# A change to a kernel

A Trainium2 kernel in raw Bass. Each change is traced through the code before it is run; then its result is given, and at the end why.

## The inputs

From the reference program:

~~~python
D_MODEL = 1024
BATCH = 1
SEQ = 512
DEPTH = 2
N_MEM = 256
EPS = 1e-6
HEAD_DIM = 128
RET_HEADS = D_MODEL // (2 * HEAD_DIM)
RET_DK = HEAD_DIM
RET_DV = HEAD_DIM
RET_CHUNK = 128
ROPE_BASE = 10000.0
HG_HEADS = D_MODEL // (2 * HEAD_DIM)
HG_DK = HEAD_DIM
HG_DV = HEAD_DIM
HG_CHUNK = 64
F_FLOOR = 1e-6
DSA_HEADS = D_MODEL // HEAD_DIM
DSA_HD = HEAD_DIM
DSA_BRANCHES = ((128, 1), (512, 4), (2048, 16))
DSA_BLOCK = 128
REL_BUCKETS = 32
REL_MAX_DIST = 2048
XA_HEADS = 4
XA_HD = D_MODEL // XA_HEADS
D_FF = ((8 * D_MODEL // 3 + 127) // 128) * 128
CONV_W = 3
N_EVEN = (DEPTH + 1) // 2
N_ODD = DEPTH // 2
EV_SIZES = (RET_HEADS * RET_DK, RET_HEADS * RET_DK, RET_HEADS * RET_DV, RET_HEADS * RET_DV,
            HG_HEADS * HG_DK, HG_HEADS * HG_DK, HG_HEADS * HG_DV, HG_HEADS * HG_DV)
EV_IN = sum(EV_SIZES)
EV_OUT = RET_HEADS * RET_DV + HG_HEADS * HG_DV
OD_IN = 3 * DSA_HEADS * DSA_HD
OD_OUT = DSA_HEADS * DSA_HD
HEAD_DIM_2 = 64
D_ATTN = D_MODEL // 2
def setup_inputs(seed=0):
    out = dict(first_inputs(seed))
    for name, value in second_inputs(seed + 1).items():
        if name != "x":
            out[name + "_2"] = value
    return out
def setup_inputs(seed=0):
    import zlib
    import numpy as np
    out = dict(_drawn_inputs(seed))
    spreads = {}
    factors = {'ev_ret_norm_g': 3.48,
     'ev_hg_norm_g': 3.3,
     'od_q_norm_g': 8.0,
     'od_k_norm_g': 8.0,
     'xa_norm_g': 8.0,
     'xa_mem_norm_g': 6.813,
     'xa_q_norm_g': 8.0,
     'xa_k_norm_g': 8.0,
     'ffn_conv_b': 4.454,
     'q_norm_g_2': 21.444,
     'k_norm_g_2': 8.0,
     'norm_ffn_g_2': 3.242,
     'pool_scale_2': 3.101}
    for name, (base, spread) in spreads.items():
        noise = np.random.default_rng([zlib.crc32(name.encode()), seed]).standard_normal(out[name].shape)
        drawn = base * np.exp(spread * noise) if base else spread * noise
        out[name] = jnp.asarray(drawn.astype(out[name].dtype))
    for name, factor in factors.items():
        out[name] = (out[name] * factor).astype(out[name].dtype)
    return out
~~~

## The kernel

This version passes the check below. Parts that the changes do not touch are left out, as marked.

~~~python
import contextlib
import math
import numpy as np
import concourse.bass as bass
from concourse import mybir
F32 = mybir.dt.float32
F32R = mybir.dt.float32r
I32 = mybir.dt.int32
ALU = mybir.AluOpType
ACT = mybir.ActivationFunctionType
AX = mybir.AxisListType
P = 128
S = 512
M = 256
D = 1024
KT = D // P
ST = S // P
# ... lines 18 to 32 left out
for _name, _n in (("mix", KT), ("q", 1), ("k", 1), ("cw", 6), ("ps", KT), ("ffn", KT)):
    P2[_name] = (sum(n for _, n in P2.values()), _n)
P2_N = sum(n for _, n in P2.values())
UNITS_1 = (70, 66)
UNITS_2 = 64
N_UNITS = sum(UNITS_1) + 2 * UNITS_2
# ... lines 39 to 44 stand in the diff
def tables():
    t = np.arange(S, dtype=np.float32)
    half = P // 2
    inv = (1.0 / (np.float32(10000.0) ** (np.arange(half, dtype=np.float32) / half))).astype(np.float32)
    ang = (t[None, :] * inv[:, None]).astype(np.float32).astype(np.float64)
    cos, sin = np.cos(ang), np.sin(ang)
# ... lines 51 to 83 left out
        self.base, self.off = 0, 0
# ... lines 85 to 90 left out
def wait(eng, sem, v):
    if not isinstance(v, int) or v > 0:
        eng.wait_ge(sem, v)
class Counts:
    def __init__(self, eng, chain_sem=None):
        self.eng, self.sem = eng, chain_sem
        self.job = Pos()
# ... lines 98 to 102 left out
        self.bc = Pos()
        self.nrm = Pos()
        self.row = Pos()
        self.lay = Pos()
# ... lines 107 to 113 left out
    def link(self, ins):
        ins.then_inc(self.sem, 1)
        self.chain.off += 1
        self.eng.wait_ge(self.sem, self.chain.v)
    @contextlib.contextmanager
    def repeat(self, n, **per):
        before = {k: (pos.base, pos.off) for k, pos in self.all.items()}
# ... lines 121 to 125 left out
        for k, (base, off) in before.items():
# ... lines 127 to 130 left out
def program(nc, a, out, scratch):
    ctx = contextlib.ExitStack()
    with ctx:
        WS_T = 44
        base = (nc.sbuf_base + 31) // 32 * 32
        ws = ctx.enter_context(nc.sbuf_tensor("ws", [P, WS_T, S], F32))
        assert nc.sbuf_base - base == WS_T * S * 4
        wsr = nc.alloc_sbuf_tensor_at("wsr", [P, WS_T, S], F32R, offset=base)
        def sb(name, shape, dt=F32):
            return ctx.enter_context(nc.sbuf_tensor(name, shape, dt))
        def sem(name):
            return ctx.enter_context(nc.semaphore(name))
# ... lines 143 to 160 left out
        fbc = sb("fbc", [8, 1])
# ... lines 162 to 165 left out
        rsb = sb("rsb", [P, 32])
        gqk = sb("gqk", [P, 6])
# ... lines 168 to 171 left out
        tick = sb("tick", [P, 1])
        G = ctx.enter_context(nc.psum_tensor("G", [P, 4, S], F32))
        psS = ctx.enter_context(nc.psum_tensor("psS", [P, 2, S], F32))
        psT = ctx.enter_context(nc.psum_tensor("psT", [P, 2, S], F32))
# ... lines 176 to 180 left out
        MEMT, MH, ML, KX, MV, XQ, XP, XPT = 0, 4, 8, 12, 16, 20, 28, 32
        OQ, OK, OV, OE, OP, OPT = 0, 8, 16, 24, 32, 36
        FQ, FK, FV, FP, CDEC, FNC, FPT, CX, CB, CC, PX_, PINV, PL = 0, 4, 8, 12, 42, 16, 24, 32, 34, 36, 38, 40, 42
        MG, GATE = 8, 16
# ... lines 185 to 193 left out
        xpt = flat(XPT, 4).rearrange("p (h k q) -> p h k q", h=2, k=2)
        ov = flat(OV, 8).rearrange("p (t c) -> p t c", c=D)
        opt = flat(OPT, 8).rearrange("p (h k q) -> p h k q", h=2, k=4)
        fpt = flat(FPT, 8).rearrange("p (h k q) -> p h k q", h=2, k=4)
# ... lines 198 to 203 left out
        raw_in = [sem("raw_in0"), sem("raw_in1")]
        wh_ready, wl_ready = sem("wh_ready"), sem("wl_ready")
        job_done, job_free, piece_done = sem("job_done"), sem("job_free"), sem("piece_done")
        act_read = sem("act_read")
        sq_ready, sq_used = sem("sq_ready"), sem("sq_used")
        ms_ready, rs_ready = sem("ms_ready"), sem("rs_ready")
        diag_ready, rb_ready = sem("diag_ready"), sem("rb_ready")
        tn_ready, nh_ready, nl_ready = sem("tn_ready"), sem("nh_ready"), sem("nl_ready")
        s_done, mx_ready, p_exp, p_ready = sem("s_done"), sem("mx_ready"), sem("p_exp"), sem("p_ready")
        t_done, pt_ready = sem("t_done"), sem("pt_ready")
        x_in, par_in, table_in = sem("x_in"), sem("par_in"), sem("table_in")
# ... lines 215 to 221 stand in the diff
        f_done, f_act, c_ready = sem("f_done"), sem("f_act"), sem("c_ready")
        ln_in, ln_ready = sem("ln_in"), sem("ln_ready")
        he_in, he_exp, hz_ready, hs_done, hm_ready = (sem("he_in"), sem("he_exp"), sem("hz_ready"),
                                                      sem("hs_done"), sem("hm_ready"))
        b33_in, b33_mask = sem("b33_in"), sem("b33_mask")
        bias_sub, bias_exp, bias_sum, bias_ln, bias_row, bias_out = (
            sem("bias_sub"), sem("bias_exp"), sem("bias_sum"), sem("bias_ln"),
            sem("bias_row"), sem("bias_out"))
        lb_sub, lb_exp = sem("lb_sub"), sem("lb_exp")
        act_y, act_g, ffn_h, ffn_ready = sem("act_y"), sem("act_g"), sem("ffn_h"), sem("ffn_ready")
        pd_ready, pdh_ready, pdl_ready = sem("pd_ready"), sem("pdh_ready"), sem("pdl_ready")
        cv_ready, cvh_ready, cvl_ready = sem("cv_ready"), sem("cvh_ready"), sem("cvl_ready")
        mg_ready, mgh_ready, mgl_ready = sem("mg_ready"), sem("mgh_ready"), sem("mgl_ready")
# ... lines 235 to 244 left out
        LAYER = dict(job=JOBS_2, unit=UNITS_2, sq=12, stat=4, bc=10, row=32, nrm=16, hd=FT // 2, piece=8,
                     lay=1, ar=14, mg=8, mh=4)
        block = ctx.enter_context(nc.Block())
        @block.sync
        def _(sp):
            sp.dma_start(x[:], a["x"]).then_inc(x_in, 16)
            for dst, s_ in ((par1[:], a["par1"]), (parx[:], a["parx"]), (par2[:], a["par2"]), (fb[:], a["fb"]),
                            (causal[:], a["causal"]), (hmask[:], a["hg_masks"])):
                sp.dma_start(dst, s_).then_inc(par_in, 16)
            for j in range(2):
                sp.dma_start(raw[:, j, :], a["units"][j]).then_inc(raw_in[j], 16)
            with sp.Fori(1, (N_UNITS + 2) // 2) as i:
                for j in range(2):
                    sp.wait_ge(wl_ready, i * 2 + (j - 1))
                    sp.dma_start(raw[:, j, :], a["units"][i * 2 + j]).then_inc(raw_in[j], 16)
            sp.wait_ge(job_free, JOBS_ALL + 2)
# ... lines 261 to 263 left out
        def _(pe):
# ... lines 265 to 267 left out
            def take_job():
                pe.wait_ge(job_free, c.job.v + 1)
            def end_job(mm):
                mm.then_inc(job_done, 1)
                c.job.off += 1
            def passes(o, w0, w1, op, k, cols, first, last, swap=False):
                u = c.unit.p
                for n, (w, h) in enumerate(((wH, op[0]), (wH, op[1]), (wL, op[0]))):
                    wt, mv = w[:, u, w0:w1], h[:, k, cols]
                    mm = pe.matmul(o, mv if swap else wt, wt if swap else mv,
                                   start=first and n == 0, stop=last and n == 2)
                return mm
# ... lines 280 to 329 left out
            def spread(w=S, lo=0, hi=P, bank=None):
                pe.wait_ge(diag_ready, c.bc.v + 1)
                pe.matmul(psT[lo:hi, c.bc.p if bank is None else bank, 0:w], ones[:, lo:hi],
                          diag[:, c.bc.p, 0:w], start=True, stop=True).then_inc(rb_ready, 1)
                c.bc.off += 1
            def residual(op, pieces=None, mem=False, operand=None, own_spread=True):
                for jj in range(4):
# ... lines 337 to 352 left out
                    if mem and jj == 1:
                        spread(w=M)
                    if jj:
                        stats("all", jj - 1)
                stats("all", 3)
                if own_spread:
                    spread()
# ... lines 360 to 387 stand in the diff
            pd_op = (wsr[:, PX_:PX_ + 2, :], wsr[:, PL:PL + 2, :])
            cv_op = (wsr[:, CC:CC + 2, :], wsr[:, CB:CB + 2, :])
            at_op = (wsr[:, FQ:FQ + 4, :], wsr[:, FK:FK + 4, :])
            def ffn():
                plain(h_op, operand=normed)
                plain(h_op)
# ... lines 394 to 416 left out
            for l in range(2):
                spread()
                if l == 0:
# ... lines 420 to 427 left out
                    pe.wait_ge(job_free, c.job.v + 2)
                    for s_ in range(18):
                        if s_ < 16:
                            h, jb = s_ // 4, s_ % 4
                            wait(pe, rp_ready, s_ - 1)
# ... lines 433 to 444 left out
                    pe.wait_ge(job_free, c.job.v + 2)
# ... lines 446 to 495 left out
                    residual(h_op, mem=True, operand=normed)
                    c.nrm.off += 8
                else:
                    for j in range(12):
                        if j < 8:
                            plain(h_op, operand=normed if j == 0 else None)
                        else:
# ... lines 503 to 519 stand in the diff
                    residual(h_op, mem=True)
                pe.wait_ge(nl_ready, c.nrm.v + 8)
                c.nrm.off += 8
                for j in range(8):
                    if j < 4:
                        plain(m_op, w=M)
# ... lines 526 to 533 left out
                        stats("pair", j - 1)
                c.nrm.off += 8
                stats("pair", 3)
                def score(r):
                    h, qt = r // ST, r % ST
                    for t in range(2):
# ... lines 540 to 551 stand in the diff
                residual(h_op)
                ffn()
            with c.repeat(2, **LAYER):
                spread()
                for j in range(10):
                    if j in (4, 5):
                        token_major(h_op)
                    else:
# ... lines 560 to 567 stand in the diff
                pe.wait_ge(c_ready, c.lay.v - 2)
                for h in range(8):
                    if h % 2 == 0:
                        take_job()
                    mm = pe.matmul(G[:, c.job.p * 2 + h % 2, :], ident[0:8, h:h + 1].to_broadcast([8, P]),
# ... lines 573 to 592 stand in the diff
                for jj in range(4):
                    take_job()
                    for t in range(2):
                        o = 2 * jj + t
                        mm = passes(G[:, c.job.p * 2 + t, :], (KT + o) * P, (KT + o + 1) * P, pd_op, o // 4,
                                    slice(0, S), True, True)
                    end_job(mm)
# ... lines 600 to 602 left out
                pe.wait_ge(cvl_ready, c.lay.v - 3)
# ... lines 604 to 623 left out
        def _(act):
# ... lines 625 to 633 left out
            def step(read=None, unit=True):
                act.wait_ge(job_done, c.job.v + 1)
                g = G[:, c.job.p * 2:c.job.p * 2 + 2, :]
                if read:
                    read(g)
                c.job.off += 1
                if unit:
                    split(job_done, c.job.v)
# ... lines 642 to 645 left out
            def store(dst, func):
                def read(g):
                    activation(dst, g, func).then_inc(act_read, 1)
                    c.ar.off += 1
                return read
# ... lines 651 to 656 left out
            def residual(pieces=False, mem=None):
# ... lines 658 to 662 left out
                for jj in range(4):
# ... lines 664 to 669 left out
                    act.wait_ge(job_free, c.job.v + 2)
# ... lines 671 to 674 left out
            def attention(rows, nk, probs, exp, copy, out_h, per_job):
                n_out = 0
                def out():
                    nonlocal n_out
                    step(store(out_h(n_out), ACT.Copy), unit=False)
                    n_out += 1
                for s_ in range(rows + LAG):
                    if s_ < rows:
                        act.wait_ge(mx_ready, c.row.v + (s_ + 1))
                        exp(s_).then_inc(p_exp, 1)
                    r = s_ - LAG
# ... lines 686 to 693 stand in the diff
                c.lay.off += 1
            def exp_plain(r, p_):
                return activation(p_, p_, ACT.Exp, bias=mxt[:, r % 4:r % 4 + 1], accum_out=den[:, r % 4:r % 4 + 1])
            def copy_rows(pt, n):
                def copy(r):
                    h, qt = r // ST, r % ST
# ... lines 700 to 703 left out
            def ffn(l):
                def pair_step(i):
                    act.wait_ge(job_done, c.job.v + 1)
                    g = G[:, c.job.p * 2:c.job.p * 2 + 2, :]
                    if l is not None:
                        for t in range(2):
                            ins = activation(sq[:, 0, t, :], g[:, t, :], ACT.Identity,
                                             bias=col1(l, "cb", i * 2 + t) if isinstance(i, int) else
                                             par1[:, l, bass.ds(i * 2 + (P1["cb"][0] + t), 1)],
                                             scale=par1[:, l, bass.ds(i * 2 + (P1["cw"][0] + 2 * FT + t), 1)])
                        ins.then_inc(act_y, 1)
                        act.wait_ge(job_free, c.job.v + 3)
# ... lines 716 to 720 left out
                    act.wait_ge(job_free, c.job.v + 3)
# ... lines 722 to 749 left out
            for l in range(2):
                if l == 0:
# ... lines 752 to 781 left out
                    for m in range(2):
                        c.job.off += 1
                        act.wait_ge(job_free, c.job.v + 2)
# ... lines 785 to 815 left out
            with c.repeat(2, chain=2, **LAYER):
                heads(h_tiles)
                act.dma_start(ws[:, PINV:PINV + 2, :], a["pool_inv"].rearrange("p (a b) -> p a b", b=S))\
                    .then_inc(pinv_in, 16)
                for j in range(10):
                    step(square if j < 4 else None)
                act.wait_ge(f_done, c.lay.v - 2)
                act.wait_ge(job_free, c.job.v + 2)
                ft = lambda n: ws[0:8, FNC + n, :]
                c.link(activation(ft(0), psT[0:8, 0, :], ACT.Abs, bias=fbc[:, 0:1]))
                c.link(activation(ft(1), ft(0), ACT.Exp, scale=-1.0))
                activation(ft(2), ft(1), ACT.Ln, bias=1.0).then_inc(f_act, 1)
                for n in range(4):
                    step(unit=False)
                probs = lambda r: ws[:, FP + r % 4, 0:(r % ST + 1) * P]
                attention(32, None, probs, lambda r: exp_plain(r, probs(r)),
                          copy_rows(fpt, lambda r: r % ST + 1), lambda m: wsr[:, FQ + 2 * m:FQ + 2 * m + 2, :], 4)
                act.wait_ge(pd_ready, c.lay.v - 3)
# ... lines 834 to 837 left out
                def gates(second):
                    for jj in range(4):
                        def read(g):
                            if second:
                                act.wait_ge(job_free, c.job.v - 1)
# ... lines 843 to 846 left out
                act.wait_ge(cv_ready, c.lay.v - 3)
# ... lines 848 to 862 left out
        def _(dve):
# ... lines 864 to 871 left out
            def step(read=None, unit=True, act_too=False):
                dve.wait_ge(job_done, c.job.v + 1)
                if act_too:
                    dve.wait_ge(act_read, c.ar.v + 1)
                    c.ar.off += 1
                g = G[:, c.job.p * 2:c.job.p * 2 + 2, :]
                if read:
                    read(g)
                else:
                    dve.wait_ge(job_free, c.job.v + 2)
                    V.memset(tick[:], 0.0).then_inc(job_free, 1)
                c.job.off += 1
                if unit:
                    split()
            def store(dst, form=lambda g: g, mul=None):
                def read(g):
                    if mul is None:
                        V.tensor_copy(dst, form(g)).then_inc(job_free, 1)
                    else:
                        V.tensor_scalar(dst, form(g), mul, None, ALU.mult).then_inc(job_free, 1)
                return read
            quarters = lambda g: g.rearrange("p a (b c) -> p (a b) c", c=256)
            def squared(m, read):
                def both(g):
                    dve.wait_ge(sq_ready, c.sq.v + (m + 1))
                    read(g)
                return both
            def rstd(pairs, cols, count):
                c.sq.off += pairs
                dve.wait_ge(sq_used, c.sq.v)
                V.tensor_scalar(ms[:, 0:cols], st[:, 0:cols], 1.0 / count, EPS, ALU.mult, ALU.add).then_inc(ms_ready, 1)
                c.stat.off += 1
                dve.wait_ge(rs_ready, c.stat.v)
            def diagonal(cols):
                wait(dve, rb_ready, c.bc.v - 1)
                for tt, col in enumerate(cols):
                    ins = V.tensor_scalar(diag[:, c.bc.p, tt * P:tt * P + P], ident[:], rsb[:, col:col + 1], None, ALU.mult)
                ins.then_inc(diag_ready, 1)
                c.bc.off += 1
            def norm(src, gain, w=S):
                dve.wait_ge(rb_ready, c.bc.v)
                bank = (c.bc.off - 1) % 2
# ... lines 914 to 922 left out
            def residual(pieces=False, mem=None):
                for jj in range(4):
# ... lines 925 to 927 left out
                    def add(g):
                        V.tensor_tensor(x[:, 2 * jj:2 * jj + 2, :], x[:, 2 * jj:2 * jj + 2, :], g, ALU.add)\
                            .then_inc(job_free, 1)
# ... lines 931 to 936 left out
            def attention(rows, probs, row, out_h, out_l, per_job):
                n_out = 0
                def out():
                    nonlocal n_out
                    def tail(g):
                        V.tensor_tensor(out_l(n_out), g, out_h(n_out).bitcast(F32), ALU.subtract).then_inc(job_free, 1)
                    step(tail, unit=False, act_too=True)
                    n_out += 1
                for s_ in range(rows + 2):
                    if s_ < rows:
                        dve.wait_ge(s_done, c.row.v + (s_ + 1))
                        row(s_)
                    r = s_ - 1
                    if 0 <= r < rows:
# ... lines 951 to 958 stand in the diff
                c.lay.off += 1
            def row_max(r, src):
                return V.tensor_reduce(mxt[:, r % 4:r % 4 + 1], src, AX.X, ALU.max, negate=True)
            def ffn(l):
                def pair_step(i):
                    dve.wait_ge(job_done, c.job.v + 1)
                    g = G[:, c.job.p * 2:c.job.p * 2 + 2, :]
                    if l is not None:
                        dve.wait_ge(act_y, c.hd.v + 1)
                        for tap, lag in ((1, 1), (0, 2)):
                            for t in range(2):
                                w = par1[:, l, bass.ds(i * 2 + (P1["cw"][0] + tap * FT + t), 1)]
                                ins = V.scalar_tensor_tensor(sq[:, 0, t, lag:S], g[:, t, 0:S - lag], w,
# ... lines 972 to 974 left out
                        ins.then_inc(job_free, 1)
                    else:
                        dve.wait_ge(act_g, c.hd.v + 1)
                        dve.wait_ge(job_free, c.job.v + 2)
                        V.memset(tick[:], 0.0).then_inc(job_free, 1)
# ... lines 980 to 985 left out
                    V.tensor_tensor(sq[:, 1], sq[:, 0], g, ALU.mult).then_inc(job_free, 1)
# ... lines 987 to 993 left out
            dve.sem_inc(job_free, 2)
# ... lines 995 to 1000 left out
            def bias_rows():
                def whole(g):
                    V.tensor_copy(bb[:, 0:2, 0:S], g[0:8]).then_inc(job_free, 1)
                def rest(g):
                    V.tensor_copy(bb[:, 2, 0:S], g[0:8, 0, :])
                    V.tensor_copy(bb[:, :, S:E_W], g[0:8, 1, 0:3 * P].rearrange("p (b w) -> p b w", b=3))\
                        .then_inc(job_free, 1)
                step(whole, unit=False)
                step(rest, unit=False)
                dve.wait_ge(job_free, c.job.v + 2)
# ... lines 1011 to 1025 left out
            def bias_sums():
                dve.wait_ge(bias_exp, 1)
                c.link(V.tensor_tensor(bs, bb[:, 0, :], bb[:, 1, :], ALU.add))
                V.tensor_tensor(bs, bs, bb[:, 2, :], ALU.add).then_inc(bias_sum, 1)
# ... lines 1030 to 1036 left out
                V.tensor_tensor(bs, bs, bm, ALU.add).then_inc(bias_row, 1)
# ... lines 1038 to 1043 left out
            for l in range(2):
                if l == 0:
                    dve.wait_ge(table_in, 32)
                    dve.wait_ge(nl_ready, c.nrm.v)
                    def rotary(dst):
                        def read(g):
# ... lines 1050 to 1052 left out
                            ins = V.tensor_tensor(tn[p1], g[p0], rot_s[p0].unsqueeze(1).to_broadcast([64, 2, S]), ALU.mult)
# ... lines 1054 to 1057 left out
                    def forget(jj):
                        def read(g):
                            f2, k2 = ws[:, CUM + 2 * jj:CUM + 2 * jj + 2, :], ws[:, KEY + 2 * jj:KEY + 2 * jj + 2, :]
                            for t in range(2):
                                h = 2 * jj + t
                                ins = V.tensor_scalar(f2[:, t, :], f2[:, t, :], oml[:, h:h + 1], lb[:, h:h + 1],
# ... lines 1064 to 1090 left out
                    V.memset(tick[:], 0.0).then_inc(ln_in, 1)
                    n_out = 0
                    for s_ in range(17):
                        if s_ < 16:
                            h, jb = s_ // 4, s_ % 4
                            w = S - jb * P
                            dve.wait_ge(rs_done, s_ + 1)
# ... lines 1098 to 1102 left out
                    for h in range(4):
                        dve.wait_ge(mean_done, h + 1)
                        V.scalar_tensor_tensor(ws[:, XC + h, :], psS[:, h % 2, :], -1.0 / P, ws[:, OS + h, :],
                                               ALU.mult, ALU.add).then_inc(xc_ready, 1)
                    def head_norm(src, gain, gate):
                        rstd(2, 16, P)
                        first = c.bc.off
                        diagonal(range(4))
                        for h in range(4):
                            if h < 3:
                                diagonal(range(4 * h + 4, 4 * h + 8))
                            dve.wait_ge(rb_ready, c.bc.v - (1 if h < 3 else 0))
# ... lines 1115 to 1128 left out
                    def mask(lev):
                        for h in range(4):
# ... lines 1131 to 1134 left out
                            if lev == 0:
                                ins = V.tensor_tensor(d, b, hmask[:, 0:1, :].to_broadcast([P, 4, P]), ALU.mult)
                            elif lev < 6:
                                ins = V.copy_predicated(d, hmask[:, lev:lev + 1, :].bitcast(I32).to_broadcast([P, 4, P]), b)
                            elif lev == 6:
                                ins = V.tensor_copy(hsx1[:, h], b[:, 0:2, :])
                            else:
                                ins = V.tensor_copy(ws[:, SX2 + h, :], psS[:, n % 2, :])
                            ins.then_inc(hm_ready, 1)
                    for lev in range(8):
# ... lines 1145 to 1150 left out
                        if lev == 0:
                            v = cum.rearrange("p (n l) -> p n l", l=4)
                            ins = V.tensor_tensor(flat(ZB, 4).rearrange("p (n l) -> p n l", l=4), v,
                                                  v[:, :, 0:1].to_broadcast([P, 512, 4]), ALU.subtract)
                        else:
# ... lines 1156 to 1159 left out
                            if half < HG_CHUNK:
                                ins = V.tensor_tensor(z1, c1, end, ALU.subtract)
                            else:
                                ins = V.tensor_copy(z1, c1)
                        ins.then_inc(he_in, 1)
# ... lines 1165 to 1170 left out
                        if lev == 0:
                            V.tensor_tensor(flat(ZA, 4), flat(ZA, 4), key, ALU.mult)
                            ins = V.tensor_tensor(flat(ZB, 4), flat(ZB, 4), gq, ALU.mult)
                        else:
                            V.tensor_tensor(z0, z0, blocks(key, half)[0], ALU.mult)
                            ins = V.tensor_tensor(z1, z1, blocks(gq, half)[1], ALU.mult)
                        ins.then_inc(hz_ready, 1)
                    mask(7)
                    for m in range(2):
                        step(store(ws[:, OS2 + 2 * m:OS2 + 2 * m + 2, :]), unit=False)
                    head_norm(OS2, lambda h: colx("hg", h), GG)
# ... lines 1182 to 1203 stand in the diff
                        h, qt = r // ST, r % ST
                        c.link(V.scalar_tensor_tensor(probs(r), psS[:, r % 2, 0:(qt + 1) * P], rsq[:, r:r + 1],
                                                      ws[:, OE + h, (3 - qt) * P:S], ALU.mult, ALU.add))
                        row_max(r, probs(r)).then_inc(mx_ready, 1)
                    attention(32, probs, row, lambda m: hH[:, 2 * m:2 * m + 2, :], lambda m: hL[:, 2 * m:2 * m + 2, :], 2)
                residual(mem=l)
# ... lines 1210 to 1217 left out
                first = c.bc.off
                diagonal((0, 1))
                for j in range(4):
                    if j < 3:
                        diagonal((2 * j + 2, 2 * j + 3))
                    def queries(g):
                        for t in range(2):
                            ins = V.tensor_scalar(ws[:, XQ + 2 * j + t, :], g[:, t, :],
                                                  gqk[:, 1 + 2 * l + t:2 + 2 * l + t], None, ALU.mult)
                        ins.then_inc(job_free, 1)
                    step(squared(j, queries))
                    dve.wait_ge(rb_ready, c.bc.v - (1 if j < 3 else 0))
                    ins = V.tensor_tensor(kx[:, 2 * j:2 * j + 2, :], kx[:, 2 * j:2 * j + 2, :],
                                          psT[:, (first + j) % 2, 0:M].unsqueeze(1).to_broadcast([P, 2, M]), ALU.mult)
                ins.then_inc(kv_ready, 1)
                rstd(4, 16, 256)
                xprobs = lambda r: ws[:, XP + r % 4, 0:M]
                def row(r):
# ... lines 1236 to 1240 left out
                norm_x(lambda k: col1(l, "ffn", k))
                ffn(l)
                if l == 0:
                    norm_x(lambda k: col1(1, "mix", k))
            with c.repeat(2, chain=CHAIN_2, **LAYER) as l:
                c.link(V.tensor_copy(pc[:], par2[:, bass.ds(l, 1), :].rearrange("p a b -> p (a b)")))
# ... lines 1247 to 1263 stand in the diff
                c.link(V.tensor_scalar(ft(3), psT[0:8, 0, :], fbc[:, 0:1], 0.0, ALU.add, ALU.min))
                c.link(V.tensor_tensor(ft(3), ft(3), ft(2), ALU.subtract))
                V.tensor_tensor_scan(ws[0:8, CDEC, :], ones[0:8, 0:1].to_broadcast([8, S]), ft(3), 0.0,
# ... lines 1267 to 1282 stand in the diff
                    n = (qt + 1) * P
                    col = ((h // 2) * 4 + qt) * 2 + h % 2
                    c.link(V.scalar_tensor_tensor(probs(r), psS[:, r % 2, 0:n], rsq[:, col:col + 1],
                                                  ws[:, FNC + h, 0:n], ALU.mult, ALU.add))
                    own = ws[:, FP + r % 4, qt * P:n]
                    c.link(V.tensor_tensor(own, own, causal[:], ALU.add))
# ... lines 1289 to 1291 left out
                for jj in range(4):
                    def pools(g):
                        for t in range(2):
                            ins = V.tensor_scalar(ws[:, MG + 2 * jj + t, :], g[:, t, :], col2("ps", 2 * jj + t), None, ALU.mult)
                        ins.then_inc(job_free, 1)
                    step(pools, unit=jj == 3)
                for jj in range(4):
                    def gated(g):
                        o = ws[:, MG + 2 * jj:MG + 2 * jj + 2, :]
                        V.tensor_tensor(o, o, ws[:, GATE + 2 * jj:GATE + 2 * jj + 2, :], ALU.mult).then_inc(job_free, 1)
                    if jj == 0:
                        dve.wait_ge(job_free, c.job.v + 2)
# ... lines 1304 to 1306 left out
                for tap, lag in ((2, 0), (1, 1), (0, 2)):
                    for t in range(2):
                        w = col2("cw", tap * 2 + t)
                        if lag == 0:
                            ins = V.tensor_scalar(y[:, t, :], z[:, t, :], w, None, ALU.mult)
                        else:
                            ins = V.scalar_tensor_tensor(y[:, t, lag:S], z[:, t, 0:S - lag], w, y[:, t, lag:S],
# ... lines 1314 to 1318 left out
                dve.wait_ge(cvh_ready, c.lay.v - 3)
                V.tensor_tensor(wsr[:, CB:CB + 2, :], y, wsr[:, CC:CC + 2, :].bitcast(F32), ALU.subtract)\
                    .then_inc(cvl_ready, 1)
                def branch(unit):
                    for jj in range(4):
                        def gated(g):
                            dve.wait_ge(mg_ready, c.mg.v + 1)
                            V.tensor_tensor(sq[:, c.mg.p], ws[:, GATE + 2 * jj:GATE + 2 * jj + 2, :], g, ALU.mult)\
                                .then_inc(job_free, 1)
# ... lines 1328 to 1338 left out
        def _(pool):
# ... lines 1340 to 1349 left out
            def rstd(dst, cols):
                pool.wait_ge(ms_ready, c.stat.v + 1)
                W.tensor_tensor(dst[:, 0:cols], ms[:, 0:cols], neghalf[:].to_broadcast([P, cols]), ALU.pow)\
                    .then_inc(rs_ready, 1)
                c.stat.off += 1
# ... lines 1355 to 1369 left out
                    c.hd.off += 1
            norm()
            for l in range(2):
                if l == 0:
                    for m in range(2):
# ... lines 1375 to 1382 stand in the diff
                rstd(rsq, 16)
                norm()
                ffn()
                if l == 0:
                    norm()
            c.job.off = sum(JOBS_1)
            c.lay.off = 3
# ... lines 1390 to 1397 stand in the diff
                u, pa, pb = ws[:, PX_:PX_ + 2, :], sq[:, 0], sq[:, 1]
                for src, dst, lag in ((u, pa, 1), (pa, pb, 2), (pb[:, 1:2, :], pa[:, 1:2, :], 4),
                                      (pa[:, 1:2, :], pb[:, 1:2, :], 8)):
                    n = src.shape[1]
                    c.link(W.tensor_tensor(dst[:, :, 0:lag], src[:, :, 0:lag],
                                           ones[:, 0:lag].unsqueeze(1).to_broadcast([P, n, lag]), ALU.mult))
                    c.link(W.tensor_tensor(dst[:, :, lag:S], src[:, :, lag:S], src[:, :, 0:S - lag], ALU.add))
# ... lines 1405 to 1409 left out
                pool.wait_ge(pdh_ready, c.lay.v - 2)
# ... lines 1411 to 1416 left out
                def merge(last):
                    for jj in range(4):
                        pool.wait_ge(job_free, c.job.v + 3)
                        o = ws[:, MG + 2 * jj:MG + 2 * jj + 2, :]
                        W.tensor_tensor(o, o, sq[:, c.mg.p], ALU.add).then_inc(mg_ready, 1)
# ... lines 1422 to 1441 left out
def _units(w, width=256):
    return [_unit(w, 0, w.shape[0] // P, c, c + width) for c in range(0, w.shape[1], width)]
def _out_units(w):
    return [_unit(w, k0, k1, c, c + 256) for c in range(0, D, 256) for k0, k1 in ((0, 8), (8, 16), (16, 22))]
def _in_units(w):
    half = w.shape[1] // 2
    return [u for c in range(0, half, 256) for u in (_unit(w, 0, KT, c, c + 256), _unit(w, 0, KT, half + c, half + c + 256))]
def kernel(**inputs):
    import concourse.bacc as bacc
    from concourse.bass_utils import run_bass_kernel_spmd as run
# ... lines 1452 to 1464 stand in the diff
            both[64 * (g % 2):64 * (g % 2) + 64, D + 256 * g:D + 256 * g + 256] = i["pool_w_2"][l, g]
        units.append(both)
        gates = w[:, 2568:]
        units += _units(gates[:, 2 * D:]) + _units(gates[:, D:2 * D])
        units += _units(i["w_conv_out_2"][l], D)
        units += _units(gates[:, 0:D]) + _units(i["w_attn_out_2"][l], 512)
# ... lines 1471 to 1495 left out
~~~

## The check

Each version is built for the chip and then run in the instruction-level simulator with its race detector on. The run must end, and the outputs must be finite and agree with the reference within bounds. A version can fail by a data race, a semaphore race, a deadlock, NaN or inf, wrong values, a read of memory that it has not written, or a refusal by the build. The simulator fills memory that was never written with NaN and refuses most reads of bytes that still belong to an earlier tile.

## Change 1, to the kernel above

~~~diff
--- before.py
+++ after.py
@@ -39,6 +39,7 @@
 JOBS_1 = (72, 66)
 JOBS_2 = 70
 LAG = 3
+PV_LAG = 5
 HG_CHUNK = 64
 E_W = 640
 CHAIN_2, CHAIN_P = 103, 12
@@ -215,7 +216,7 @@
         mem_in, e_in, pinv_in = sem("mem_in"), sem("e_in"), sem("pinv_in")
         consts = sem("consts")
         dve_chain, act_chain, pool_chain = sem("dve_chain"), sem("act_chain"), sem("pool_chain")
-        kv_ready = sem("kv_ready")
+        kv_ready, keys_ready = sem("kv_ready"), sem("keys_ready")
         out_done = sem("out_done")
         rs_done, rp_ready = sem("rs_done"), sem("rp_ready")
         mean_done, xc_ready = sem("mean_done"), sem("xc_ready")
@@ -360,28 +361,26 @@
             def attention(rows, nk, probs, score, pv, per_job, scores_read):
                 pe.wait_ge(kv_ready, c.lay.v + 1)
                 pe.wait_ge(ms_ready, c.stat.v)
-                def head(h):
-                    pe.wait_ge(pt_ready, c.row.v + (h + 1) * ST)
-                    if h % per_job == 0:
-                        take_job()
-                    mm = pv(h)
-                    if h % per_job == per_job - 1:
-                        end_job(mm)
-                for s_ in range(rows + LAG):
+                for s_ in range(rows + PV_LAG):
                     if s_ < rows:
                         wait(pe, scores_read, c.row.v + (s_ - 1))
                         score(s_).then_inc(s_done, 1)
                     r = s_ - LAG
-                    if r >= 0:
+                    if 0 <= r < rows:
                         pe.wait_ge(p_ready, c.row.v + (r + 1))
                         wait(pe, pt_ready, c.row.v + (r - 1))
                         for kt in range(nk(r)):
                             mm = pe.transpose(psT[:, r % 2, kt * P:kt * P + P], probs(r)[:, kt * P:kt * P + P],
                                               ident[:])
                         mm.then_inc(t_done, 1)
-                        if r % ST == 0 and r >= ST:
-                            head(r // ST - 1)
-                head(rows // ST - 1)
+                    r = s_ - PV_LAG
+                    if r >= 0:
+                        pe.wait_ge(pt_ready, c.row.v + (r + 1))
+                        if r % (ST * per_job) == 0:
+                            take_job()
+                        mm = pv(r // ST, r % ST)
+                        if r % (ST * per_job) == ST * per_job - 1:
+                            end_job(mm)
                 c.row.off += rows
                 c.lay.off += 1
             h_op, m_op, a_op = (hH, hL), (mH, mL), (aH, aL)
@@ -503,17 +502,18 @@
                             token_major(h_op)
                         if 1 <= j <= 8:
                             stats("tile", (j - 1) % 4)
+                        if 5 <= j <= 8:
+                            spread()
+                            spread()
                     c.nrm.off += 8
-                    for h in range(8):
-                        spread()
                     def score(r):
                         h, qt = r // ST, r % ST
                         return pe.matmul(psS[:, r % 2, 0:(qt + 1) * P], ws[:, OQ + h, qt * P:qt * P + P],
                                          ws[:, OK + h, 0:(qt + 1) * P], start=True, stop=True)
-                    def pv(h):
-                        for kt in range(ST):
-                            mm = pe.matmul(G[:, c.job.p * 2 + h % 2, kt * P:S], ov[:, kt, h * P:h * P + P],
-                                           opt[:, h % 2, kt, kt * P:S], start=(kt == 0), stop=(kt == ST - 1))
+                    def pv(h, qt):
+                        for kt in range(qt + 1):
+                            mm = pe.matmul(G[:, c.job.p * 2 + h % 2, qt * P:qt * P + P], ov[:, kt, h * P:h * P + P],
+                                           opt[:, h % 2, kt, qt * P:qt * P + P], start=(kt == 0), stop=(kt == qt))
                         return mm
                     attention(32, lambda r: r % ST + 1, lambda r: ws[:, OP + r % 4, :], score, pv, 2, mx_ready)
                     pe.wait_ge(job_free, c.job.v + 2)
@@ -540,12 +540,12 @@
                         mm = pe.matmul(psS[:, r % 2, 0:M], ws[:, XQ + 2 * h + t, qt * P:qt * P + P],
                                        kx[:, 2 * h + t, :], start=(t == 0), stop=(t == 1))
                     return mm
-                def pv(h):
+                def pv(h, qt):
                     for t in range(2):
                         for kt in range(2):
-                            mm = pe.matmul(G[:, c.job.p * 2 + t, :],
+                            mm = pe.matmul(G[:, c.job.p * 2 + t, qt * P:qt * P + P],
                                            xv[:, kt, h * 256 + t * P:h * 256 + t * P + P],
-                                           xpt[:, h % 2, kt, :], start=(kt == 0), stop=(kt == 1))
+                                           xpt[:, h % 2, kt, qt * P:qt * P + P], start=(kt == 0), stop=(kt == 1))
                     return mm
                 attention(16, lambda r: 2, lambda r: ws[:, XP + r % 4, 0:M], score, pv, 1, p_exp)
                 pe.wait_ge(job_free, c.job.v + 2)
@@ -560,8 +560,12 @@
                         plain(h_op, operand=normed if j == 0 else None)
                     if 1 <= j <= 4:
                         stats("half", (j - 1) % 2, npairs=2)
+                    if 5 <= j <= 8:
+                        for b in range(2):
+                            spread(lo=64 * b, hi=64 * b + 64, bank=j % 2)
                 c.nrm.off += 8
                 take_unit()
+                pe.wait_ge(job_free, c.job.v + 1)
                 for k in range(KT):
                     mm = passes(psT[:, 0, :], k * P, k * P + P, h_op, k, slice(0, S), k == 0, k == KT - 1)
                 mm.then_inc(f_done, 1)
@@ -573,20 +577,18 @@
                                    ws[0:8, CDEC, :], start=True, stop=True)
                     if h % 2 == 1:
                         end_job(mm)
-                for b in range(8):
-                    spread(lo=64 * (b % 2), hi=64 * (b % 2) + 64, bank=(b // 2) % 2)
                 def score(r):
                     h, qt = r // ST, r % ST
                     lo = 64 * (h % 2)
                     return pe.matmul(psS[:, r % 2, 0:(qt + 1) * P],
                                      ws[lo:lo + 64, FQ + h // 2, qt * P:qt * P + P],
                                      ws[lo:lo + 64, FK + h // 2, 0:(qt + 1) * P], start=True, stop=True)
-                def pv(h):
+                def pv(h, qt):
                     lo = 64 * (h % 2)
-                    for kt in range(ST):
-                        mm = pe.matmul(G[lo:lo + 64, c.job.p * 2 + (h // 2) % 2, kt * P:S],
-                                       ws[:, FV + kt, h * 64:h * 64 + 64], fpt[:, h % 2, kt, kt * P:S],
-                                       start=(kt == 0), stop=(kt == ST - 1))
+                    for kt in range(qt + 1):
+                        mm = pe.matmul(G[lo:lo + 64, c.job.p * 2 + (h // 2) % 2, qt * P:qt * P + P],
+                                       ws[:, FV + kt, h * 64:h * 64 + 64], fpt[:, h % 2, kt, qt * P:qt * P + P],
+                                       start=(kt == 0), stop=(kt == qt))
                     return mm
                 attention(32, lambda r: r % ST + 1, lambda r: ws[:, FP + r % 4, :], score, pv, 4, mx_ready)
                 pe.wait_ge(pdl_ready, c.lay.v - 3)
@@ -686,8 +688,8 @@
                     if r >= 0:
                         act.wait_ge(t_done, c.row.v + (r + 1))
                         copy(r).then_inc(pt_ready, 1)
-                    h = (s_ - LAG - 1) // ST - 1
-                    if s_ % ST == (LAG + 1) % ST and h >= 0 and h % per_job == per_job - 1:
+                    h = (s_ - PV_LAG) // ST - 1
+                    if (s_ - PV_LAG) % ST == 0 and h >= 0 and h % per_job == per_job - 1:
                         out()
                 out()
                 c.row.off += rows
@@ -951,8 +953,8 @@
                         dve.wait_ge(p_exp, c.row.v + (r + 1))
                         c.link(V.reciprocal(rden[:, r % 4:r % 4 + 1], den[:, r % 4:r % 4 + 1]))
                         V.tensor_scalar(probs(r), probs(r), rden[:, r % 4:r % 4 + 1], None, ALU.mult).then_inc(p_ready, 1)
-                    h = (s_ - LAG - 1) // ST - 1
-                    if s_ % ST == (LAG + 1) % ST and h >= 0 and h % per_job == per_job - 1:
+                    h = (s_ - PV_LAG) // ST - 1
+                    if (s_ - PV_LAG) % ST == 0 and h >= 0 and h % per_job == per_job - 1:
                         out()
                 out()
                 c.row.off += rows
@@ -1182,22 +1184,29 @@
                 else:
                     for j in range(12):
                         if j < 4:
-                            step(squared(j, store(ws[:, OQ + 2 * j:OQ + 2 * j + 2, :], mul=gqk[:, 0:1])))
+                            step(squared(j, store(ws[:, OK + 2 * j:OK + 2 * j + 2, :])))
                         elif j < 8:
                             if j == 4:
                                 rstd(4, 32, P)
-                            step(squared(j - 4, store(ws[:, OK + 2 * (j - 4):OK + 2 * (j - 4) + 2, :])))
+                                first = c.bc.off
+                                diagonal(range(4))
+                                diagonal(range(4, 8))
+                            step(squared(j - 4, store(ws[:, OQ + 2 * (j - 4):OQ + 2 * (j - 4) + 2, :], mul=gqk[:, 0:1])))
                         else:
                             step(store(ov[:, :, (j - 8) * 256:(j - 8) * 256 + 256], quarters))
+                        if 5 <= j <= 8:
+                            dve.wait_ge(rb_ready, c.bc.v)
+                            for h in (2 * j - 10, 2 * j - 9):
+                                ins = V.tensor_tensor(ws[:, OK + h, :], ws[:, OK + h, :], psT[:, (first + h) % 2, :], ALU.mult)
+                            if j < 8:
+                                for h in (2 * j - 8, 2 * j - 7):
+                                    diagonal(range(4 * h, 4 * h + 4))
+                            else:
+                                ins.then_inc(keys_ready, 1)
                     rstd(4, 32, P)
-                    first = c.bc.off
-                    diagonal(range(4))
-                    for h in range(8):
-                        if h < 7:
-                            diagonal(range(4 * h + 4, 4 * h + 8))
-                        dve.wait_ge(rb_ready, c.bc.v - (1 if h < 7 else 0))
-                        ins = V.tensor_tensor(ws[:, OK + h, :], ws[:, OK + h, :], psT[:, (first + h) % 2, :], ALU.mult)
-                    ins.then_inc(kv_ready, 1)
+                    dve.wait_ge(keys_ready, 1)
+                    dve.wait_ge(job_free, c.job.v + 2)
+                    V.memset(tick[:], 0.0).then_inc(kv_ready, 1)
                     dve.wait_ge(e_in, 16)
                     probs = lambda r: ws[:, OP + r % 4, 0:(r % ST + 1) * P]
                     def row(r):
@@ -1247,17 +1256,28 @@
                 V.tensor_copy(fbc[:], fb[:, bass.ds(l, 1)])
                 V.tensor_scalar(gqk[:, 5:6], col2("q", 0), col2("k", 0), 64 ** -0.5, ALU.mult, ALU.mult)
                 norm_x(lambda k: col2("mix", k))
+                k_cols = lambda b: [((b // 2) * 4 + tt) * 2 + b % 2 for tt in range(4)]
                 for j in range(10):
                     if j < 2:
-                        step(squared(j, store(ws[:, FQ + 2 * j:FQ + 2 * j + 2, :], mul=gqk[:, 5:6])))
+                        step(squared(j, store(ws[:, FK + 2 * j:FK + 2 * j + 2, :])))
                     elif j < 4:
                         if j == 2:
                             rstd(2, 32, 64)
-                        step(squared(j - 2, store(ws[:, FK + 2 * (j - 2):FK + 2 * (j - 2) + 2, :])))
+                            diagonal(k_cols(0))
+                            diagonal(k_cols(1))
+                        step(squared(j - 2, store(ws[:, FQ + 2 * (j - 2):FQ + 2 * (j - 2) + 2, :], mul=gqk[:, 5:6])))
                     elif j < 6:
                         step(store(ws[:, FV:FV + 4, (j - 4) * 256:(j - 4) * 256 + 256], quarters))
                     else:
                         step(store(ws[:, CX + 2 * (j - 6):CX + 2 * (j - 6) + 2, :]))
+                    if 5 <= j <= 8:
+                        dve.wait_ge(rb_ready, c.bc.v)
+                        ins = V.tensor_tensor(ws[:, FK + j - 5, :], ws[:, FK + j - 5, :], psT[:, j % 2, :], ALU.mult)
+                        if j < 8:
+                            diagonal(k_cols(2 * j - 8))
+                            diagonal(k_cols(2 * j - 7))
+                        else:
+                            ins.then_inc(keys_ready, 1)
                 rstd(2, 32, 64)
                 ft = lambda n: ws[0:8, FNC + n, :]
                 dve.wait_ge(f_act, c.lay.v - 2)
@@ -1267,16 +1287,9 @@
                                      ALU.mult, ALU.add).then_inc(c_ready, 1)
                 for m in range(4):
                     step(store(ws[:, FNC + 2 * m:FNC + 2 * m + 2, :], mul=-1.0), unit=False)
-                k_cols = lambda b: [((b // 2) * 4 + tt) * 2 + b % 2 for tt in range(4)]
-                diagonal(k_cols(0))
-                diagonal(k_cols(1))
-                for t in range(4):
-                    if t < 3:
-                        diagonal(k_cols(2 * t + 2))
-                        diagonal(k_cols(2 * t + 3))
-                    dve.wait_ge(rb_ready, c.bc.v - (2 if t < 3 else 0))
-                    ins = V.tensor_tensor(ws[:, FK + t, :], ws[:, FK + t, :], psT[:, t % 2, :], ALU.mult)
-                ins.then_inc(kv_ready, 1)
+                dve.wait_ge(job_free, c.job.v + 2)
+                dve.wait_ge(keys_ready, c.lay.v - 1)
+                V.memset(tick[:], 0.0).then_inc(kv_ready, 1)
                 probs = lambda r: ws[:, FP + r % 4, 0:(r % ST + 1) * P]
                 def row(r):
                     h, qt = r // ST, r % ST
@@ -1375,8 +1388,8 @@
                         rstd(rsb, 16)
                         tails(h_h[4 * m:4 * m + 4], h_l[4 * m:4 * m + 4])
                 else:
+                    rstd(rsb, 32)
                     rstd(rsq, 32)
-                    rstd(rsb, 32)
                 norm(m_h, m_l, M)
                 norm()
                 rstd(rsb, 8)
@@ -1390,8 +1403,8 @@
             c.sq.off, c.bc.off, c.row.off, c.piece.off = 0, 0, 0, 0
             with c.repeat(2, chain=CHAIN_P, job=JOBS_2, stat=4, nrm=16, hd=FT // 2, lay=1, mg=8, mh=4):
                 norm()
+                rstd(rsb, 32)
                 rstd(rsq, 32)
-                rstd(rsb, 32)
                 pool.wait_ge(job_free, c.job.v + 12)
                 pool.wait_ge(kv_ready, c.lay.v + 1)
                 pool.wait_ge(pinv_in, (c.lay.v - 2) * 16)
@@ -1452,13 +1465,14 @@
     i = {k: np.asarray(v) for k, v in inputs.items()}
     units = []
     for l in range(2):
-        units += _units(i["ev_w_in"][0] if l == 0 else i["od_w_in"][0])
+        od = i["od_w_in"][0]
+        units += _units(i["ev_w_in"][0]) if l == 0 else _units(od[:, D:2 * D]) + _units(od[:, 0:D]) + _units(od[:, 2 * D:])
         units += _units(i["ev_w_out"][0] if l == 0 else i["od_w_out"][0])
         units += _units(i["xa_w_kv"][l]) + _units(i["xa_w_q"][l]) + _units(i["xa_w_o"][l])
         units += _in_units(i["ffn_w_in"][l]) + _out_units(i["ffn_w_out"][l])
     for l in range(2):
         w = i["w_in_2"][l]
-        units += _units(w[:, 0:1536]) + _units(w[:, 1544:2568])
+        units += _units(w[:, 512:1024]) + _units(w[:, 0:512]) + _units(w[:, 1024:1536]) + _units(w[:, 1544:2568])
         both = np.zeros((P, UNIT), np.float32)
         both[:, 0:D].reshape(P, KT, P)[:, :, 0:8] = w[:, 1536:1544].reshape(KT, P, 8).transpose(1, 0, 2)
         for g in range(4):
~~~

### Trace

1. Hunks in order.
- Constants: adds `PV_LAG = 5`.
- Semaphores: adds `keys_ready`.
- PE attention: PV goes from per head to per row, five trips behind the score. Touches psT, G, `pt_ready` and jobs.
- PE layer l=1: eight spreads move into jobs 5 to 8, two each; `pv(h, qt)` writes 128-column blocks of G.
- PE cross attention: the same block form on G, with `xpt`.
- PE pooled layers: spreads move into j=5..8 on psT bank `j%2`; adds `pe.wait_ge(job_free, c.job.v + 1)` before the forget matmul into `psT[:, 0, :]`; the later spreads go; `pv(h, qt)`.
- ACT and DVE attention: `out()` now falls at `(s_ - PV_LAG) % ST == 0`.
- DVE l=1: keys are projected first, the multiplies by psT move into j=5..8, and `keys_ready` then `kv_ready` signal.
- DVE pooled layers: the same, with FK, FQ and psT bank `j%2`.
- Pool: `rsb` is computed before `rsq`, in both places.
- Host: unit order becomes K, Q, V.

2. Host against device. For l=1, `od[:, D:2*D]` gives four K units, matching j<4 into OK; Q follows at j=4..7 into OQ, then V. In pooled layers 512:1024 is two K units into FK, 0:512 goes to FQ, then V. The first statistics are now the keys'. `diagonal` reads `rsb` and the rows read `rsq`, and Pool fills them in that order. DVE waits `rs_ready` before the second `ms`, so `ms` is not overwritten early. This closes.

3. Row PV, rows=32, per_job=2. At s_=5, r=0: wait `pt_ready` 1, take the job, one matmul on kt 0. At s_=12, r=7 (h=1, qt=3): four matmuls, then end_job. Output block qt needs key tiles 0..qt, and copies of rows up to r supply them. At s_=36, r=31: the last job ends. Does `start=True` on block 1 damage block 0? The Trainium skill (PSUM) says it clears bits over the bank and quadrants, not data. Block 0's group has already stopped and is never accumulated again, so its values stay. In the cross version each t has its own bank and its groups run one after another. Closed.

4. Can a copy overwrite `fpt[:, h % 2]` too early? Row r reuses the place of row r-8. pv(r-8) is issued at s_=r-3, while the transpose of r, whose `t_done` ACT awaits, is issued at s_=r+3. MATMULs complete in program order, so the old reads are finished. The same holds for `opt` and `xpt`.

5. `out()` timing. Head h ends on PE at s_=4h+8, and `out` sits at s_=4h+9. With 32 rows and per_job 2: s_=13, 21, 29, then the tail. With per_job 4: 21, then the tail. With 16 rows and per_job 1: 9, 13, 17, then the tail; DVE's range reaches 17. Could this hang? PE reaching 4h+8 needs `p_ready` of row 4h+5 and a score release of row 4h+6 or 4h+7, which ACT and DVE supply on earlier trips. The next job uses the other pair of banks; with per_job 1, head h+2 takes its job at s_=4h+13, after `out`. No cycle appears. The first pooled output goes to FQ..FQ+1 at s_=21, when heads 0 to 3 have been scored. Closed.

6. Spreads in l=1. DVE at j=4 issues diagonals 0 and 1; PE spreads them after job 5; DVE waits `rb_ready`, multiplies OK+0 and OK+1, then issues diagonals 2 and 3. At j=8, heads 6 and 7 are multiplied and `keys_ready` rises to 1. Eight diagonals meet eight spreads, and a bank is rewritten only after a diagonal issued behind its read in DVE's FIFO. OK stores of jobs 0..3 precede the multiplies, since job 5 needs `job_free` 6, the release of job 3. `kv_ready` follows waits on `keys_ready` and all jobs.

7. `keys_ready` in the pooled layers. `f_act` is awaited at `c.lay.v - 2`, equal to 1 the first time, so `lay.v` is 3 and the target is 2: one increment from l=1 and one from here. The second trip gives 3. No `c.link` call is added or removed, so `CHAIN_2` stands.

8. Pooled spreads. Banks are 1, 0, 1, 0 for j=5..8, two halves each. DVE multiplies FK+0..3 from the same banks and issues the next two diagonals behind each multiply but the last, at j=8. Bank 1 is written at j=7 behind diagonals issued after the j=6 multiply, itself after the j=5 read. Ordered.

9. Who orders the forget matmul behind the last read of bank 0? PE writes `psT[:, 0, :]` on all 128 partitions. The last DVE reader is the j=8 multiply, `psT[:, j%2, :]` with 8%2=0. Take the layer base as 0. `dve.sem_inc(job_free, 2)` makes freeing job k bring the value to k+3. After ten jobs `c.job.v` is 10, so the new wait asks for 11, the release of job 8. DVE's order at j=8 is `step(store(...))`, whose `tensor_copy` carries that eleventh increment, then `split()`, then `dve.wait_ge(rb_ready, c.bc.v)`, then the multiply. The increment comes before the read, not after it.

10. Does another wait cover it? PE's last `diag_ready` value, for the j=8 spreads, was raised after the j=7 multiply. Job 9's `take_job` asks for 10, the release of job 7. `take_unit` needs unit 10; its body is left out, but `split` is called after each step and ACT passes it `c.job.v` on `job_done`, which fits a two-slot buffer where step 8 splits unit 10, again before the j=8 multiply. `keys_ready`, raised by that multiply, is awaited only by DVE. `kv_ready` is awaited by PE only in attention, after the forget matmul. Job 9's release, 12, would imply the multiply has been passed, but PE asks for 11.

11. Job 9's matmuls make actual overlap less likely, yet elapsed time is not an order. If DVE lags, PE writes the bank while DVE reads it: FK+3 may be scaled by forget logits, and the Trainium skill on PSUM calls a TensorE write with a VectorE read on one bank and quadrant a collision. Before the change no key spread preceded this matmul.

12. Weighing. The counts, PV groups, buffer reuse and output schedule close. One fault remains: psT bank 0 in each pooled layer, the j=8 key multiply against the forget matmul, with a wait one job short. The printed lines give no edge for it; only the left-out unit handling could. The forecast is a data race on PSUM reported by the detector.

Verdict before the run: it fails with a data race (chance of passing: 20 in 100).

### Result

The version failed with a data race.

~~~text
PsumBankConflict: PSUM bank conflict (core 0): PE WRITE(psT) and the earlier DVE READ(psT) both use PSUM bank 6, partitions 0-31, and nothing orders them: the earlier instruction is DVE instruction #1030 and engine PE is only synchronized with DVE instructions through #1029.
Prior Instruction I-14174 : DVE TensorTensor wait:S[rb_ready]>=R[DVE_tmp_14171] out=[dt.float32@ws_set+3584:[[22528, 128], [1, 512]]] in=[dt.float32@ws_set+3584:[[22528, 128], [1, 512]], dt.float32@psT_set:[[1024, 128], [1, 512]]] op=AluOpType.mult  update:S[keys_ready]++1
Current Instruction I-7813 :  PE Matmult wait:S[job_free]>=R[PE_tmp_7810] out=[dt.float32@psT_set:[[1024, 128], [1, 512]]] in=[dt.float32r@hH_set:[[4096, 128], [1, 512]], dt.float32r@wH_set:[[4096, 128], [1, 128]]] start_tensor_calc=True stop_tensor_calc=False tile_size=(128, 128) tile_position=(0, 0) 
~~~

## Trying a fix

Step 9 found this fault. DVE #1030, the read of psT bank 0 that updates `keys_ready`, is the j=8 multiply; PE I-7813 is the first forget matmul, synchronized only through #1029. Its `job_free` wait must reach job 9's release, which DVE issues behind that multiply.

~~~diff
--- before.py
+++ after.py
@@ -566,5 +566,5 @@
                 c.nrm.off += 8
                 take_unit()
-                pe.wait_ge(job_free, c.job.v + 1)
+                pe.wait_ge(job_free, c.job.v + 2)
                 for k in range(KT):
                     mm = passes(psT[:, 0, :], k * P, k * P + P, h_op, k, slice(0, S), k == 0, k == KT - 1)
~~~

With base 0 the wait now asks for 12, the increment on job 9's `tensor_copy`, which follows the j=8 multiply in DVE's queue. PE has already ended job 9 and issued all eight spreads, so DVE can reach that release without the forget matmul and no cycle forms. No semaphore count or allocation changes. A remaining risk is a second conflict that this report hid, in attention or in left-out unit handling; the printed orders make it unlikely. Chance of passing: 87 in 100.

The patched version passed the check.

The run confirms that the wait for job 9's release orders the two bank 0 accesses in the simulator; the patched version was not run on a chip. It cures the fault with slightly more order than needed, giving up any overlap of the forget matmul with job 9's `tensor_copy`. A PE wait on `keys_ready` for `c.lay.v - 1` would name the multiply itself. No other printed place needs mending.

## Why change 1 failed

An increment does not vouch for what its engine does after it. The added wait counts job 8's `tensor_copy`, and `step(store(...))` stands above the multiply in the j=8 trip. Before the change the spreads and key multiplies came after the forget matmul, so no key read could meet it.

A chip could be harmed: the Trainium skill (PSUM) says a TensorE write and a VectorE read on one bank and quadrant at once raise an error and can return wrong data. Whether they overlap in time there is not run.

The trace in hindsight. The forecast was right. Steps 9 and 10 decided it, the first by placing job 8's release before the multiply, the second by ruling out the other waits. Step 10 rested on left-out lines for `take_unit` and `split`; the message settles that doubt, since no edge reaches the multiply. Step 11's scaling of FK+3 by forget logits is a possible outcome, not run. The patched version, which differs from the failing one in one wait count, supports the closures of steps 2 to 8 in the simulator.

To carry over. When a PSUM read is moved behind a job's release increment on the same engine, check that the next writer of that bank waits for something raised by the read itself, or by a compute instruction or a drain behind it, because the job count alone vouches only for what came before its increment.
